# A change to a kernel

A Trainium2 kernel in raw Bass. Each change is traced through the code before it is run; then its result is given, and at the end why.

## The inputs

From the reference program:

~~~python
D_MODEL = 1024
BATCH = 1
SEQ = 2048
DEPTH = 1
DEC_BATCH = 8
DEC_SEQ = 16
PAST_LEN = 128
CHUNK = 64
D_MIX = D_MODEL
D_A = D_MIX // 2
D_B = D_MIX - D_A
N_GROUPS_A = 4
GROUP_DIM_A = D_A // N_GROUPS_A
GMLP_CHUNK = 128
N_HEADS_B = 8
HEAD_DIM_B = D_B // N_HEADS_B
LEFT_CHUNKS = 8
BAND = (LEFT_CHUNKS + 1) * CHUNK
MAX_REL = 128
N_REL = 2 * MAX_REL + 1
D_IN = 3 * D_A + 4 * D_B
ALPHA = (2 * DEPTH) ** 0.25
BETA = (8 * DEPTH) ** -0.25
LN_EPS = 1e-5
kernel_name = "hybrid_gmlp_bandattn_stream_step"
_drawn_inputs = setup_inputs
def setup_inputs(seed: int = 0) -> dict:
    key = jax.random.key(seed)
    ks = jax.random.split(key, 13)
    kv_past = min(LEFT_CHUNKS * CHUNK, PAST_LEN)
    def nrm(k, shape):
        return jax.random.normal(k, shape, jnp.float32)
    return {
        'x_prompt': nrm(ks[0], (BATCH, SEQ, D_MODEL)),
        'x_sample': nrm(ks[1], (DEC_BATCH, DEC_SEQ, D_MODEL)),
        'cache_k': nrm(ks[2], (DEPTH, DEC_BATCH, kv_past, N_HEADS_B, HEAD_DIM_B)),
        'cache_v': nrm(ks[3], (DEPTH, DEC_BATCH, kv_past, N_HEADS_B, HEAD_DIM_B)),
        'w_in': nrm(ks[4], (DEPTH, D_MODEL, D_IN)) * (D_MODEL ** -0.5),
        'w_sgu': nrm(ks[5], (DEPTH, N_GROUPS_A, GMLP_CHUNK, GMLP_CHUNK)) * (GMLP_CHUNK ** -0.5),
        'b_sgu': 1.0 + 0.1 * nrm(ks[6], (DEPTH, N_GROUPS_A, GMLP_CHUNK)),
        'ln_v_g': 1.0 + 0.1 * nrm(ks[7], (DEPTH, D_A)),
        'ln_v_b': 0.02 * nrm(ks[8], (DEPTH, D_A)),
        'rel_bias': 0.2 * nrm(ks[9], (DEPTH, N_HEADS_B, N_REL)),
        'w_out': nrm(ks[10], (DEPTH, D_MIX, D_MODEL)) * (D_MIX ** -0.5 * BETA),
        'ln_g': 1.0 + 0.1 * nrm(ks[11], (DEPTH, D_MODEL)),
        'ln_b': 0.02 * nrm(ks[12], (DEPTH, D_MODEL)),
    }
def setup_inputs(seed=0):
    import zlib
    import numpy as np
    out = dict(_drawn_inputs(seed))
    spreads = {}
    factors = {'b_sgu': 4.051, 'ln_v_b': 2.957, 'rel_bias': 8.0, 'ln_b': 2.906}
    for name, (base, spread) in spreads.items():
        noise = np.random.default_rng([zlib.crc32(name.encode()), seed]).standard_normal(out[name].shape)
        drawn = base * np.exp(spread * noise) if base else spread * noise
        out[name] = __import__('jax').numpy.asarray(drawn.astype(out[name].dtype))
    for name, factor in factors.items():
        out[name] = (out[name] * factor).astype(out[name].dtype)
    return out
~~~

## The kernel

This version passes the check below. Parts that the changes do not touch are left out, as marked.

~~~python
import numpy as np
import concourse.bass as bass
from concourse import mybir
from contextlib import ExitStack
P = 128
D = 1024
KC = D // P
SEQ = 2048
SB, SN = 8, 16
T = SEQ + SB * SN
TILES = T // P
PTILES = SEQ // P
GRP = 4
HD = 64
HEADS = 8
PAST = 128
SKEYS = PAST + SN
WIN = 640
CLIP = 128
REL = 6 * P
KEEP = 512
NEAR = 320
CHUNKS = [(0, 512), (512, 512), (1024, 384), (1408, 384), (1792, 384)]
NCH = len(CHUNKS)
PIECES = [(0, k0, k0 + 1) for k0 in range(KC)] + [(c, k0, k0 + 2) for c in range(1, NCH) for k0 in range(0, KC, 2)]
PIECES_OF = [[m for m, (c, _, _) in enumerate(PIECES) if c == n] for n in range(NCH)]
ALPHA = 2.0 ** 0.25
EPS = 1e-5
QSCALE = -(HD ** -0.5)
MASKED = 3.0e38
KR = 6
TAIL = 4
IDLE_PRODUCTS = 9
GROUPS = [("z", 0), ("z", 1)] + [("va", g) for g in range(GRP)]
# ... lines 35 to 37 left out
NGROUPS = len(GROUPS)
SINGLE = range(6, 24)
V_FIRST = 24
SLOT = [4, None, 0, 1, 2, 3, 4, 0, 1, 2, 3, 4, 0, 1, 2, 3, 4, 0, 1, 2, 0, 1, 3, 4, 0, 1, 2, 3]
LOADED_BEFORE = [SLOT[2:i].count(s) for i, s in enumerate(SLOT)]
LOADS_IN = {i: [i + 2] for i in SINGLE}
LOADS_IN.update({6: [7, 8], 22: [24, 25, 26], 23: [27]})
SPLITS_IN = {(i, 2): [i + 1] for i in SINGLE}
SPLITS_IN.update({(23, 0): [24], (23, 1): [25], (23, 2): [26], (23, 3): [27]})
V_EARLY = 12
def projections():
    events = [("chunk", i, c) for c in range(NCH) for i in range(2)]
    events += [("va", t) for t in range(TILES)]
    events += [("chunk", i, c) for i in SINGLE for c in range(NCH)]
    return events + [("v", t) for t in range(TILES)]
EVENTS = projections()
DONE = {event: n + 1 for n, event in enumerate(EVENTS)}
# ... lines 55 to 64 left out
BANK, BANK_USED = banks()
def stores():
    place, count, turn = {}, [0] * 4, 0
# ... lines 68 to 81 left out
STAGED, STORES = stores()
OPENING_STORES = [len(range(s, 2 * NCH, 4)) for s in range(4)]
STORES_BEFORE_V = [STORES[0], STORES[1], STAGED["v", 0][0][1], STAGED["v", 1][0][1]]
def counted(kinds):
    out = {}
    for event in EVENTS:
        if event[0] == "chunk" and GROUPS[event[1]][0] in kinds:
            out[event] = len(out) + 1
    return out
HANDED = counted(("z", "za", "q", "k"))
U_COUNT = counted(("u",))
ZA_COUNT = counted(("za",))
def key_tiles(t):
    return min(t, 4) + 1
UNITS = [(t, p) for t in range(PTILES) for p in range(GRP)]
NU = len(UNITS)
def turned_copies(u):
    n = key_tiles(UNITS[u][0])
    return (n > 4) + (2 if u % 2 and n >= 4 else 1)
def before(count):
    out = [0]
    for u in range(NU):
        out.append(out[-1] + count(u))
    return out
COPIES_BEFORE = before(turned_copies)
TURNED_BEFORE = before(lambda u: 4 if key_tiles(UNITS[u][0]) > 4 else 2)
V_CYCLES = TILES - V_EARLY
CYCLES = V_CYCLES + 2 * TILES
START = [V_CYCLES + 2 * n for n in range(TILES)]
STORE = [START[n] + (3 if n < TILES - TAIL else 2) for n in range(TILES)]
X_LOAD = [V_CYCLES, V_CYCLES] + [STORE[n - 2] for n in range(2, TILES)]
POOL_TILES = TILES - TAIL
SLOTS = 6
STREAM_IN = [V_CYCLES + 2 + 2 * b for b in range(SB)]
def at_cycle(cycle, later):
    return [b for b in range(SB) if STREAM_IN[b] + later == cycle]
def key_runs(t):
    if t == 2:
        return [(0, 1, 0), (0, 3, P)]
    if t < 4:
        return [(0, t + 1, 0)]
    first = (t - 4) % KR
    n = min(5, KR - first)
    n = 3 if n == 5 else n
    return [(first, n, 512 - n * P), ((first + n) % KR, 5 - n, 512)]
def score_columns(t):
    return (key_runs(t)[0][2], 512 if t == 2 else key_tiles(t) * P)
def skewed(s_skew, heads, queries, past, keys):
    first = WIN - 1 - past
    flat = s_skew.rearrange("h i m -> h (i m)")[heads, first:first + queries * REL]
    return flat.rearrange("h (i m) -> i h m", m=REL)[:, :, 0:keys]
def hybrid_stream_step(nc, x, x_t, w_all, w_o, w_sgu, b_sgu, ln_v_g, ln_v_b, rel_rev, ln_g, ln_b,
                       cache_k, cache_v, y_out, v_all, k_tail, gv_out):
    f32, f32r = mybir.dt.float32, mybir.dt.float32r
    ALU = mybir.AluOpType
    ACT = mybir.ActivationFunctionType
    ctx = ExitStack()
    with ctx:
        def dram(name, shape, dt=f32):
            return nc.dram_tensor(name, shape, dt).ap()
        def sem(name):
            return ctx.enter_context(nc.semaphore(name))
# ... lines 144 to 151 left out
        def at(name, offset, shape, dt=f32):
            return nc.alloc_sbuf_tensor_at(name, [P, *shape], dt, offset=base + offset)
        x_at = [2 * KC * 4 * t0 for t0, _ in CHUNKS]
# ... lines 155 to 161 left out
        u_at, here = here, here + 4 * T
# ... lines 163 to 176 left out
        ident = at("ident", here + 4096, [P])
# ... lines 178 to 181 left out
        slab = ctx.enter_context(nc.sbuf_tensor("slab", [P, (here + base - nc.sbuf_base) // 4], f32))
        q = [at(f"q{s}", x_at[0] + 4096 * s, [2 * GRP, P], f32r) for s in range(2)]
        k = at("k", x_at[0] + 8192, [2 * GRP, KR * P], f32r)
        bias = at("bias", x_at[1], [2 * NEAR + HEADS * NEAR])
        prob = [at(f"prob{s}", x_at[1] + 12800 + 2560 * s if s < 5 else u_at + 5120, [WIN]) for s in range(SLOTS)]
        pt = [at("pt0", x_at[1] + 27136, [10, P]), at("pt1", u_at, [10, P])]
        low, den, rden = (at(name, x_at[1] + 32256 + 64 * j, [SLOTS + 1]) for j, name in enumerate(("low", "den", "rden")))
        stats_o = at("stats_o", x_at[1] + 32448, [12])
# ... lines 190 to 208 left out
        pts, prob_s = at("pts", st_at, [2, P]), at("prob_s", st_at + 1024, [SKEYS])
        ysb = at("ysb", st_at + 4096, [GRP, P])
        vnew = at("vnew", st_at + 6144, [512])
        s_out = ctx.enter_context(nc.psum_tensor("s_out", [P, 3, 512], f32))
        s_one = ctx.enter_context(nc.psum_tensor("s_one", [P, 2, 512], f32))
        pt_both = ctx.enter_context(nc.psum_tensor("pt_ps", [P, 2, 8, HD], f32))
        o_ps = ctx.enter_context(nc.psum_tensor("o_ps", [P, 512], f32))
        s_ps = [s_out[:, 0:2].rearrange("p a b -> p (a b)"), s_one[:].rearrange("p a b -> p (a b)")]
        out_ps = s_out[:, 2]
        fifth_ps = s_out[:, 1:3, P:2 * P]
        bank = [s_ps[0][:, 0:512], s_ps[0][:, 512:1024], s_ps[1][:, 0:512], s_ps[1][:, 512:1024],
                pt_both[:, 0].rearrange("p g t -> p (g t)")]
        mix_ps = [o_ps[:], out_ps]
        const_ready = sem("const_ready")
        zeroed = sem("zeroed")
        par_loaded = sem("par_loaded")
# ... lines 225 to 269 left out
        biased = sem("biased")
# ... lines 271 to 273 left out
        turned = sem("turned")
        pt_copied = sem("pt_copied")
# ... lines 276 to 280 left out
        out_read = sem("out_read")
# ... lines 282 to 303 left out
        s_turned = sem("s_turned")
        s_copied = sem("s_copied")
# ... lines 306 to 309 left out
        def w_high(i):
            return big_w[:, 0] if SLOT[i] is None else ring[:, SLOT[i], 0]
        def w_low(i):
            return big_w[:, 1] if SLOT[i] is None else ring[:, SLOT[i], 1]
        def w_raw(i):
            return big_raw[:] if SLOT[i] is None else raw[SLOT[i]][:]
        def piece(m):
            c, k0, k1 = PIECES[m]
            return c, (slice(None), slice(k0, k1), slice(None))
        def slot(unit, h):
            return (2 * unit + h) % SLOTS
        def out_bank(half):
            return s_ps[0][:, 0:512] if V_CYCLES + half > NU // 2 and half % 2 else out_ps
        def out_free(half):
            return half - 1 if V_CYCLES + half > NU // 2 else half
        def has_fifth(unit):
            return 0 <= unit < NU and key_tiles(UNITS[unit][0]) > 4
        def closes_tile(unit):
            return 0 <= unit < NU and UNITS[unit][1] == GRP - 1
        block = ctx.enter_context(nc.Block())
        @block.sync
        def _(sp):
            for m in range(len(PIECES)):
                c, held = piece(m)
                t0, n = CHUNKS[c]
                sp.dma_start(x_raw[c][held], x_t[:, held[1], t0:t0 + n]).then_inc(x_loaded[m], 16)
            def store_chunk(i, c):
                kind, g = GROUPS[i]
# ... lines 338 to 356 left out
            def load_mixb(m):
                g, c = divmod(m, NCH)
                t0, n = CHUNKS[c]
                sp.dma_start(mixb[m % 2][:, 0:n], s_mix[g, :, t0:t0 + n]).then_inc(mixb_loaded[m % 2], 16)
# ... lines 361 to 403 left out
            def store_v(t):
                (s, _), (b, used) = STAGED["v", t][0], BANK["v", t]
                sp.wait_ge(evac[b], used + 1)
                sp.dma_start(v_all[t * P:t * P + P, :], st[s][:]).then_inc(st_stored[s], 16)
# ... lines 408 to 412 left out
            def load_v(t):
                s, before = STAGED["v", t][0]
                sp.wait_ge(st_stored[s], 16 * (before + 1))
                sp.dma_start(v[t % KR][:], v_all[t * P:t * P + P, :]).then_inc(v_loaded[t % 2], 16)
            def load_z(t):
                sp.dma_start(z[t % 2][:], s_z[:, :, t * P:t * P + P].rearrange("g c t -> c g t")).then_inc(z_loaded[t % 2], 16)
            def load_y(n):
                if n >= 2:
                    sp.wait_ge(out_done, 2 * n - 2)
                sp.dma_start(yr[n % 2][:, 0:GRP, :], s_y[:, :, n * P:n * P + P].rearrange("k c t -> c k t")).then_inc(y_loaded[n % 2], 16)
            def load_x(n):
                if n >= 2:
                    sp.wait_ge(r_stored[n % 2], 16 * (n // 2))
                sp.dma_start(r[n % 2][:], x[n * P:n * P + P, :]).then_inc(r_loaded[n % 2], 16)
            def load_wo(j):
                h, k0 = j // 4, 2 * (j % 4)
                sp.dma_start(wo_raw[h][:, k0:k0 + 2, :], w_o[h, :, k0:k0 + 2, :]).then_inc(wo_loaded[j], 16)
            def load_keys(b):
                sp.dma_start(kt[:, :, 0:PAST], cache_k[b, :, :, :]).then_inc(k_loaded, 16)
            def load_values(b):
                sp.dma_start(vc[:], cache_v[b, :, :]).then_inc(vs_loaded, 16)
                sp.dma_start(vnew[0:SN, :], v_all[SEQ + b * SN:SEQ + b * SN + SN, :]).then_inc(vs_loaded, 16)
# ... lines 435 to 450 left out
            for cycle in range(CYCLES + 2):
# ... lines 452 to 458 left out
                    load_z(1)
                if 1 <= cycle < V_CYCLES:
                    store_v(V_EARLY + cycle - 1)
                if cycle == START[0] - 3:
                    sp.wait_ge(proj_done, DONE["v", 13])
                    for j in range(4):
                        load_wo(j)
# ... lines 466 to 596 left out
        def _(act):
            def load_z_w(i, j):
                k_j = slice(2 * j, 2 * j + 2)
                act.dma_start(w_raw(i)[:, k_j, :], w_all[i, :, k_j, :]).then_inc(z_w_loaded[i][j], 16)
            def z_high(i, j):
                k_j = slice(2 * j, 2 * j + 2)
                act.wait_ge(z_w_loaded[i][j], 16)
                nc.scalar.activation(w_high(i)[:, k_j, :], w_raw(i)[:, k_j, :], ACT.Copy).then_inc(z_w_high, 1)
            def load_w(i):
                act.dma_start(w_raw(i), w_all[i, :, :, :]).then_inc(w_loaded[SLOT[i]], 16)
            def high(i):
                act.wait_ge(w_loaded[SLOT[i]], 16 * LOADED_BEFORE[i] + 16)
                nc.scalar.activation(w_high(i), w_raw(i), ACT.Copy).then_inc(wh_done, 1)
# ... lines 610 to 648 left out
            def copy_v(t):
                (s, stored), (b, _) = STAGED["v", t][0], BANK["v", t]
                act.wait_ge(proj_done, DONE["v", t])
                act.wait_ge(st_stored[s], 16 * stored)
                nc.scalar.activation(st[s][:], bank[b], ACT.Copy).then_inc(evac[b], 1)
# ... lines 654 to 696 left out
            def copy_turned(unit):
                if not 0 <= unit < NU:
                    return
                n = key_tiles(UNITS[unit][0])
                if n > 4:
                    act.wait_ge(turned, TURNED_BEFORE[unit] + 2)
                    held = pt[unit % 2][:, 8:10, :].rearrange("p g (h t) -> p h g t", h=2)
                    nc.scalar.activation(held, fifth_ps.rearrange("p h (g t) -> p h g t", g=2), ACT.Copy).then_inc(pt_copied, 1)
                act.wait_ge(turned, TURNED_BEFORE[unit + 1])
                if unit == 1:
                    act.wait_ge(ya_full, GRP * NCH)
                m = min(8, 2 * n)
                at_m = [slice(0, 4), slice(4, 8)] if unit % 2 and n >= 4 else [slice(0, m)]
                for blocks in at_m:
                    held = pt[unit % 2][:, blocks, :].rearrange("p g (h t) -> p h g t", h=2)
                    nc.scalar.activation(held, pt_both[:, :, blocks, :], ACT.Copy).then_inc(pt_copied, 1)
            def exponent(unit, h):
                if not 0 <= unit < NU:
                    return
                n = score_columns(UNITS[unit][0])[1]
                s = slot(unit, h)
                act.wait_ge(biased, 2 * unit + h + 1)
                nc.scalar.activation(prob[s][:, 0:n], prob[s][:, 0:n], ACT.Exp, bias=low[:, s:s + 1], scale=-1.0,
                                     accum_out=den[:, s:s + 1]).then_inc(expd, 1)
            def stream_exponent(b):
                act.wait_ge(s_biased, b + 1)
                nc.scalar.activation(prob_s[:], prob_s[:], ACT.Exp, bias=low[:, SLOTS:SLOTS + 1], scale=-1.0,
                                     accum_out=den[:, SLOTS:SLOTS + 1]).then_inc(s_expd, 1)
            def place_stream(b):
                at_b = slice(b * SN, b * SN + SN)
                if b == 0:
                    act.wait_ge(qd_zero, 1)
                else:
                    act.wait_ge(s_scored, b)
                nc.scalar.activation(kt[:, :, PAST:SKEYS], ks[:, :, at_b], ACT.Copy).then_inc(q_ready, 1)
                nc.scalar.activation(qd[0:HD, :, 0:SN], qs[0:HD, :, at_b], ACT.Copy).then_inc(q_ready, 1)
                nc.scalar.activation(qd[HD:P, :, SN:2 * SN], qs[HD:P, :, at_b], ACT.Copy).then_inc(q_ready, 1)
            def copy_stream(b):
                if b == 0:
                    act.wait_ge(st_stored[0], 16 * STORES[0])
                else:
                    act.wait_ge(s_weighed, b)
                act.wait_ge(s_turned, 2 * (b + 1))
                past, new = (pt_both[:, half].rearrange("p g t -> p (g t)")[:, 0:P] for half in range(2))
                nc.scalar.activation(pts[:, 0, :], past, ACT.Copy).then_inc(s_copied, 1)
                nc.scalar.activation(pts[0:SN, 1, :], new[0:SN], ACT.Copy).then_inc(s_copied, 1)
            def keep_sums(b):
                act.wait_ge(s_weighed, b + 1)
                nc.scalar.activation(so[:], o_ps[:, 0:P], ACT.Copy).then_inc(so_kept, 1)
            def y_high_part(n):
                act.wait_ge(y_loaded[n % 2], 16 * (n // 2 + 1))
                if n < PTILES:
                    act.wait_ge(gated, n + 1)
                    nc.scalar.activation(yh[n % 2][:], yr[n % 2][:], ACT.Copy).then_inc(y_high, 1)
                else:
                    act.wait_ge(ys_ready, 2 * SB)
                    nc.scalar.activation(yh[n % 2][:, GRP:KC, :], ysb[:], ACT.Copy)
                    nc.scalar.activation(yh[n % 2][:, 0:GRP, :], yr[n % 2][:, 0:GRP, :], ACT.Copy).then_inc(y_high, 1)
            def centre(n):
                act.wait_ge(shifted, n + 1)
                nc.scalar.activation(r[n % 2][:], r[n % 2][:], ACT.Identity, bias=shift[n % 2][:],
                                     scale=rstd[n % 2][:]).then_inc(centred, 1)
            for cycle in range(CYCLES):
                copy_turned(2 * cycle - 3)
                exponent(2 * cycle - 1, 0)
                copy_turned(2 * cycle - 2)
                exponent(2 * cycle - 1, 1)
                for h in range(2):
                    exponent(2 * cycle, h)
                for b in at_cycle(cycle, 0):
                    stream_exponent(b)
                if 1 <= cycle < V_CYCLES:
                    copy_v(V_EARLY + cycle - 1)
                for n in range(TILES):
                    if START[n] - 2 == cycle:
                        y_high_part(n)
                for b in at_cycle(cycle, 2):
                    keep_sums(b)
                for n in range(POOL_TILES):
                    if START[n] + 2 == cycle:
                        centre(n)
                for b in at_cycle(cycle, -1):
                    place_stream(b)
                for b in at_cycle(cycle, 1):
                    copy_stream(b)
                if cycle == V_CYCLES - 1:
                    copy_v(V_EARLY + cycle)
        @block.vector
        def _(dve):
# ... lines 786 to 790 left out
            def low_part(i):
                dve.wait_ge(wh_done, i - 1)
                nc.vector.tensor_tensor(w_low(i), w_raw(i), w_high(i).bitcast(f32),
                                        ALU.subtract).then_inc(w_ready, 1)
# ... lines 795 to 904 left out
            def add_stream_bias(b):
                if b == 0:
                    dve.wait_ge(sbias_loaded, 16 * HEADS)
                    dve.wait_ge(st_stored[0], 16 * STORES[0])
                else:
                    dve.wait_ge(s_turned, 2 * b)
                dve.wait_ge(s_scored, b + 1)
                dve.nop(nofuse=True)
                nc.vector.tensor_tensor_reduce(out=prob_s[:], in0=s_ps[0][:, 0:SKEYS], in1=sbias[:], scale=1.0,
                                               scalar=MASKED, op0=ALU.add, op1=ALU.min,
                                               accum_out=low[:, SLOTS:SLOTS + 1]).then_inc(s_biased, 1)
            def normalise(unit, h):
                if not 0 <= unit < NU:
                    return
                t, _ = UNITS[unit]
                lo, n = P if t == 2 else 0, score_columns(t)[1]
                s, count = slot(unit, h), 2 * unit + h + 1
                dve.wait_ge(expd, count)
                nc.vector.reciprocal(rden[:, s:s + 1], den[:, s:s + 1]).then_inc(rden_ready, 1)
                dve.wait_ge(rden_ready, count)
                nc.vector.tensor_scalar(prob[s][:, lo:n], prob[s][:, lo:n], rden[:, s:s + 1], None,
                                        ALU.mult).then_inc(normed, 1)
            def normalise_stream(b):
                dve.wait_ge(s_expd, b + 1)
                nc.vector.reciprocal(rden[:, SLOTS:SLOTS + 1], den[:, SLOTS:SLOTS + 1]).then_inc(s_rden_ready, 1)
                dve.wait_ge(s_rden_ready, b + 1)
                nc.vector.tensor_scalar(prob_s[:], prob_s[:], rden[:, SLOTS:SLOTS + 1], None, ALU.mult).then_inc(s_normed, 1)
            def gate(t):
                dve.wait_ge(z_loaded[t % 2], 16 * (t // 2 + 1))
                if t >= 2:
                    dve.wait_ge(out_done, 2 * t - 2)
                dve.wait_ge(weighed, GRP * (t + 1))
                nc.vector.scalar_tensor_tensor(out=yr[t % 2][:, GRP:KC, :],
                                               in0=o_ps[:].rearrange("p (g t) -> p g t", g=GRP), scalar=0.5,
                                               in1=z[t % 2][:], op0=ALU.mult, op1=ALU.mult).then_inc(gated, 1)
            def gate_stream(b):
                at_b = slice(b * SN, b * SN + SN)
                dve.wait_ge(zs_loaded, 16)
                if b == 0:
                    dve.wait_ge(st_stored[2], 16 * STORES[2])
                dve.wait_ge(so_back, b + 1)
                o = o_ps[:, P:2 * P].rearrange("p (g t) -> p g t", g=GRP)
                for h in range(2):
                    rows = slice(HD * h, HD * h + HD)
                    nc.vector.scalar_tensor_tensor(out=ysb[rows, :, at_b], in0=o[rows, :, SN * h:SN * h + SN],
                                                   scalar=0.5, in1=zs[rows, :, at_b], op0=ALU.mult,
                                                   op1=ALU.mult).then_inc(ys_ready, 1)
            def residual(n, h):
                at_h = slice(512 * h, 512 * h + 512)
                if h == 0:
                    dve.wait_ge(r_loaded[n % 2], 16 * (n // 2 + 1))
                dve.wait_ge(out_done, 2 * n + h + 1)
                nc.vector.scalar_tensor_tensor(out=r[n % 2][:, at_h], in0=r[n % 2][:, at_h], scalar=ALPHA,
                                               in1=out_bank(2 * n + h), op0=ALU.mult, op1=ALU.add).then_inc(out_read, 1)
            def statistics(n, h):
                at_h = slice(512 * h, 512 * h + 512)
                dve.wait_ge(out_read, 2 * n + h + 1)
                nc.vector.bn_stats(stats_o[:, 6 * h:6 * h + 6], r[n % 2][:, at_h]).then_inc(half_stats, 1)
# ... lines 963 to 969 left out
            def finish(n):
# ... lines 971 to 976 left out
                for part in range(2):
                    at_d = slice(D // 2 * part, D // 2 * (part + 1))
                    nc.vector.scalar_tensor_tensor(out=r[n % 2][:, at_d], in0=r[n % 2][:, at_d], scalar=rstd[n % 2][:],
                                                   in1=offset[:, at_d], op0=ALU.mult, op1=ALU.add).then_inc(last_ready, 1)
            def biases(unit):
                if unit < NU:
                    for h in range(2):
                        add_bias(unit, h)
            def y_low_part(n):
                dve.wait_ge(y_high, n + 1)
                if n < PTILES:
                    nc.vector.tensor_tensor(yl[n % 2][:], yr[n % 2][:], yh[n % 2][:].bitcast(f32),
                                            ALU.subtract).then_inc(y_split, 1)
                else:
                    nc.vector.tensor_tensor(yl[n % 2][:, GRP:KC, :], ysb[:], yh[n % 2][:, GRP:KC, :].bitcast(f32), ALU.subtract)
                    nc.vector.tensor_tensor(yl[n % 2][:, 0:GRP, :], yr[n % 2][:, 0:GRP, :],
                                            yh[n % 2][:, 0:GRP, :].bitcast(f32), ALU.subtract).then_inc(y_split, 1)
            for cycle in range(CYCLES):
                biases(2 * cycle)
                if closes_tile(2 * cycle - 3):
                    gate(UNITS[2 * cycle - 3][0])
                for b in at_cycle(cycle, 0):
                    add_stream_bias(b)
                for n in range(TILES):
                    if START[n] - 1 == cycle:
                        y_low_part(n)
                for unit in (2 * cycle - 1, 2 * cycle):
                    for h in range(2):
                        normalise(unit, h)
                for b in at_cycle(cycle, 0):
                    normalise_stream(b)
                n, h = divmod(cycle - V_CYCLES, 2)
                if n >= 0:
                    residual(n, h)
                for b in at_cycle(cycle, 2):
                    gate_stream(b)
                biases(2 * cycle + 1)
                if n >= 0:
# ... lines 1015 to 1020 left out
        def _(pe):
# ... lines 1022 to 1036 left out
            def project_tile(kind, t, k0, k1):
                b, used = BANK[kind, t]
                c = max(n for n in range(NCH) if CHUNKS[n][0] <= t * P)
                cols = slice(t * P - CHUNKS[c][0], t * P - CHUNKS[c][0] + P)
                if k0 == 0:
                    if t == 0:
                        pe.wait_ge(w_ready, (6 if kind == "va" else NGROUPS) - 2)
                    if used:
                        pe.wait_ge(evac[b], used)
                out = bank[b].rearrange("p (g t) -> p g t", g=GRP)
                for kc in range(k0, k1):
                    for a, (xx, side) in enumerate(((xh[c], 0), (xh[c], 1), (xl[c], 0))):
                        last = nc.tensor.matmul(out, xx[:, kc, cols], ring[:, 0:GRP, side, kc, :],
                                                start=kc == 0 and a == 0, stop=kc == KC - 1 and a == 2)
                if k1 == KC:
                    last.then_inc(proj_done, 1)
# ... lines 1053 to 1094 left out
            def scores(unit):
                if unit >= NU:
                    return
                t, p = UNITS[unit]
                if p == 0:
                    pe.wait_ge(qk_loaded[t % 2], 32 * (t // 2 + 1))
                if unit == 0:
                    for b in (0, 2):
                        pe.wait_ge(evac[b], BANK_USED[b])
                if (t, p) == (4, 0):
                    for b in (1, 3):
                        pe.wait_ge(evac[b], BANK_USED[b])
                if unit > 0:
                    pe.wait_ge(biased, 2 * unit)
                if has_fifth(unit - 3):
                    pe.wait_ge(pt_copied, COPIES_BEFORE[unit - 3] + 1)
                for b in at_cycle(unit // 2, 0):
                    if unit % 2:
                        pe.wait_ge(s_biased, b + 1)
                runs = key_runs(t)
                for first, count, at_c in runs:
                    for i, (a, c) in enumerate(((0, 0), (0, 1), (1, 0))):
                        for h in range(2):
                            rows = slice(HD * h, HD * h + HD)
                            last = nc.tensor.matmul(s_ps[h][:, at_c:at_c + count * P], q[t % 2][rows, a * GRP + p, :],
                                                    k[rows, c * GRP + p, first * P:(first + count) * P],
                                                    start=i == 0, stop=i == 2)
                            if i == 2 and first == runs[-1][0] and at_c == runs[-1][2]:
                                last.then_inc(scored, 1)
            def stream_scores(b, cycle):
                pe.wait_ge(k_loaded, 16 * (b + 1))
                pe.wait_ge(q_ready, 3 * (b + 1))
                pe.wait_ge(biased, min(4 * cycle + 1, 2 * NU))
                for p in range(GRP):
                    last = nc.tensor.matmul(s_ps[0][2 * SN * p:2 * SN * (p + 1), 0:SKEYS], qd[:, p, :], kt[:, p, :],
                                            start=True, stop=True)
                last.then_inc(s_scored, 1)
            def turn(unit, halves_out):
                if not 0 <= unit < NU:
                    return
                t, _ = UNITS[unit]
                nk = key_tiles(t)
                pe.wait_ge(normed, 2 * unit + 2)
                if has_fifth(unit):
                    pe.wait_ge(biased, min(2 * (unit + 2) + 1, 2 * NU))
                    pe.wait_ge(out_read, halves_out)
                    for h in range(2):
                        for half in range(2):
                            rows = slice(HD * half, HD * half + HD)
                            last = nc.tensor.transpose(fifth_ps[:, half, HD * h:HD * h + HD],
                                                       prob[slot(unit, h)][rows, 4 * P:5 * P], ident[rows, rows])
                            if h == 1:
                                last.then_inc(turned, 1)
                if unit == 0:
                    pe.wait_ge(evac[4], BANK_USED[4])
                else:
                    pe.wait_ge(pt_copied, COPIES_BEFORE[unit])
                for b in at_cycle((unit + 1) // 2, 1):
                    if unit % 2:
                        pe.wait_ge(s_copied, 2 * (b + 1))
                lo, blocks = P if t == 2 else 0, min(8, 2 * nk)
                for i in range(blocks):
                    b, h = i // 2, i % 2
                    for half in range(2):
                        rows = slice(HD * half, HD * half + HD)
                        last = nc.tensor.transpose(pt_both[:, half, i, :], prob[slot(unit, h)][rows, lo + b * P:lo + (b + 1) * P],
                                                   ident[rows, rows])
                        if i == blocks - 1:
                            last.then_inc(turned, 1)
            def turn_stream(b, cycle):
                pe.wait_ge(s_normed, b + 1)
                pe.wait_ge(pt_copied, COPIES_BEFORE[2 * cycle - 1])
                past, new = (pt_both[:, half].rearrange("p g t -> p (g t)")[:, 0:P] for half in range(2))
                nc.tensor.transpose(past, prob_s[:, 0:PAST], ident[:]).then_inc(s_turned, 1)
                nc.tensor.transpose(new[0:SN], prob_s[:, PAST:SKEYS], ident[:]).then_inc(s_turned, 1)
            def weigh(unit):
                if not 0 <= unit < NU:
                    return
                t, p = UNITS[unit]
                nk = key_tiles(t)
                if p == 0:
                    if t:
                        pe.wait_ge(gated, t)
                    else:
                        pe.wait_ge(mixed, TILES)
                    streams = len([b for b in range(SB) if STREAM_IN[b] + 2 <= 2 * t + 1])
                    if streams:
                        pe.wait_ge(ys_ready, 2 * streams)
                    pe.wait_ge(v_loaded[t % 2], 16 * (t // 2 + 1))
                pe.wait_ge(pt_copied, COPIES_BEFORE[unit] + (nk > 4) + 1)
                for b in range(nk):
                    if b == 2:
                        pe.wait_ge(pt_copied, COPIES_BEFORE[unit + 1])
                    for h in range(2):
                        last = nc.tensor.matmul(o_ps[64 * h:64 * h + 64, p * P:(p + 1) * P],
                                                v[(t + 1 - nk + b) % KR][:, p * P + 64 * h:p * P + 64 * h + 64],
                                                pt[unit % 2][:, 2 * b + h, :], start=b == 0, stop=b == nk - 1,
                                                skip_group_check=True)
                last.then_inc(weighed, 1)
            def weigh_stream(b, cycle):
                pe.wait_ge(s_copied, 2 * (b + 1))
                pe.wait_ge(gated, (cycle - 1) // 2)
                pe.wait_ge(vs_loaded, 32 * (b + 1))
                for src, vals in ((pts[:, 0, :], vc), (pts[0:SN, 1, :], vnew)):
                    n = PAST if vals is vc else SN
                    for g in range(GRP):
                        cols = slice(2 * SN * g, 2 * SN * (g + 1))
                        last = nc.tensor.matmul(o_ps[cols, 0:P], src[:, cols], vals[0:n, g * P:(g + 1) * P],
                                                start=vals is vc, stop=vals is vnew, skip_group_check=True,
                                                tile_position=(0, 2 * SN * g))
                last.then_inc(s_weighed, 1)
            def turn_back(b):
                pe.wait_ge(so_kept, b + 1)
                nc.tensor.transpose(o_ps[:, P:2 * P], so[:], ident[:]).then_inc(so_back, 1)
            def project_out(n, h, c0, c1):
                if h == 0 and c0 == 0:
                    pe.wait_ge(y_split, n + 1)
                if n == 0:
                    pe.wait_ge(wo_done, 4 * h + c1 // 2)
                half = 2 * n + h
                if c0 == 0:
                    if half:
                        pe.wait_ge(out_read, out_free(half))
                    else:
                        pe.wait_ge(mixed, TILES)
                for c in range(c0, c1):
                    for a, (y, w) in enumerate(((yh, wo_h), (yh, wo_l), (yl, wo_h))):
                        last = nc.tensor.matmul(out_bank(half), y[n % 2][:, c, :], w[h][:, c, :],
                                                start=c == 0 and a == 0, stop=c == KC - 1 and a == 2)
                if c1 == KC:
                    last.then_inc(out_done, 1)
            def middle(cycle):
                if cycle < V_CYCLES:
                    project_tile("v", V_EARLY + cycle, 0, KC if cycle == V_CYCLES - 1 else KC // 2)
                    return
                n, h = divmod(cycle - V_CYCLES, 2)
                if has_fifth(2 * cycle - 2):
                    pe.wait_ge(pt_copied, COPIES_BEFORE[2 * cycle - 2] + 1)
                project_out(n, h, 0, 4)
                for b in at_cycle(cycle, 2):
                    weigh_stream(b, cycle)
                project_out(n, h, 4, 8)
            for cycle in range(CYCLES):
                halves_out = cycle - V_CYCLES
                scores(2 * cycle)
                weigh(2 * cycle - 3)
                turn(2 * cycle - 2, halves_out)
                for b in at_cycle(cycle, 0):
                    stream_scores(b, cycle)
                middle(cycle)
                for b in at_cycle(cycle, 1):
                    turn_stream(b, cycle)
                for b in at_cycle(cycle, 2):
                    turn_back(b)
                scores(2 * cycle + 1)
                weigh(2 * cycle - 2)
                turn(2 * cycle - 1, halves_out + 1)
                if cycle < V_CYCLES - 1:
                    project_tile("v", V_EARLY + cycle, KC // 2, KC)
def lay_out(x_prompt, x_sample, cache_k, cache_v, w_in, w_sgu, b_sgu, ln_v_g, ln_v_b, rel_bias, w_out, ln_g, ln_b):
    c = np.ascontiguousarray
    w_in, w_out = np.asarray(w_in)[0], np.asarray(w_out)[0]
    x = np.concatenate([np.asarray(x_prompt).reshape(SEQ, D), np.asarray(x_sample).reshape(SB * SN, D)])
    base = {"u": 0, "va": 512, "za": 1024, "q": 1536, "k": 2048, "v": 2560, "z": 3072}
    groups = [w_in[:, base[kind] + g * P:base[kind] + g * P + P] for kind, g in GROUPS]
    w_all = np.stack([g.reshape(KC, P, P).transpose(1, 0, 2) for g in groups])
    return {
        "x": c(x),
        "x_t": c(x.T.reshape(KC, P, T).transpose(1, 0, 2)),
        "w_all": c(w_all),
        "w_o": c(w_out.reshape(KC, P, 2, 512).transpose(2, 1, 0, 3)),
        "w_sgu": c(np.asarray(w_sgu)[0].transpose(2, 0, 1)), "b_sgu": c(np.asarray(b_sgu).reshape(-1)),
        "ln_v_g": c(np.asarray(ln_v_g)[0]), "ln_v_b": c(np.asarray(ln_v_b)[0]),
        "rel_rev": c(np.asarray(rel_bias)[0][:, ::-1]),
        "ln_g": c(np.asarray(ln_g)[0]), "ln_b": c(np.asarray(ln_b)[0]),
        "cache_k": c(np.asarray(cache_k).reshape(SB, PAST, GRP, P).transpose(0, 3, 2, 1)),
        "cache_v": c(np.asarray(cache_v).reshape(SB, PAST, HEADS * HD)),
    }
def kernel(x_prompt, x_sample, cache_k, cache_v, w_in, w_sgu, b_sgu, ln_v_g, ln_v_b, rel_bias, w_out, ln_g, ln_b):
# ... lines 1274 to 1278 left out
    args = {n: nc.dram_tensor(n, a.shape, mybir.dt.from_np(a.dtype), kind="ExternalInput").ap()
            for n, a in arrays.items()}
    outs = {"y_out": (T, D), "v_all": (T, HEADS * HD), "k_tail": (GRP, P, T - SEQ + KEEP), "gv_out": (SB * SN, 512)}
    for n, shape in outs.items():
        args[n] = nc.dram_tensor(n, shape, mybir.dt.float32, kind="ExternalOutput").ap()
# ... lines 1284 to 1293 left out
~~~

## The check

Each version is built for the chip and then run in the instruction-level simulator with its race detector on. The run must end, and the outputs must be finite and agree with the reference within bounds. A version can fail by a data race, a semaphore race, a deadlock, NaN or inf, wrong values, a read of memory that it has not written, or a refusal by the build. The simulator fills memory that was never written with NaN and refuses most reads of bytes that still belong to an earlier tile. The race detector takes semaphore waits and drains, with what follows from them, as order. Queue order serves between TensorE's matmuls and transposes, except in the row-tile case below; on another engine it does not order a compute instruction's write after an earlier compute instruction's read, whatever the distance. It also counts as data races, when nothing orders them, two engines on one PSUM bank and 32-partition quadrant, reads included; two matmuls from different row tiles of one tiling mode into one bank and quadrant; and two Pool instructions in which different Q7 cores both read or both write the same 16 partitions, the cores being counted from each operand's start partition. A wait on an engine's compute instruction covers its earlier compute instructions. Most reads of SBUF or PSUM bytes last written under another tensor's name are refused, padding included.

## Change 1, to the kernel above

~~~diff
--- before.py
+++ after.py
@@ -44,7 +44,7 @@
 LOADS_IN.update({6: [7, 8], 22: [24, 25, 26], 23: [27]})
 SPLITS_IN = {(i, 2): [i + 1] for i in SINGLE}
 SPLITS_IN.update({(23, 0): [24], (23, 1): [25], (23, 2): [26], (23, 3): [27]})
-V_EARLY = 12
+V_EARLY = 13
 def projections():
     events = [("chunk", i, c) for c in range(NCH) for i in range(2)]
     events += [("va", t) for t in range(TILES)]
@@ -96,23 +96,22 @@
 UNITS = [(t, p) for t in range(PTILES) for p in range(GRP)]
 NU = len(UNITS)
 def turned_copies(u):
-    n = key_tiles(UNITS[u][0])
-    return (n > 4) + (2 if u % 2 and n >= 4 else 1)
+    return 2 if key_tiles(UNITS[u][0]) > 4 else 1
 def before(count):
     out = [0]
     for u in range(NU):
         out.append(out[-1] + count(u))
     return out
 COPIES_BEFORE = before(turned_copies)
-TURNED_BEFORE = before(lambda u: 4 if key_tiles(UNITS[u][0]) > 4 else 2)
+TURNED_BEFORE = before(lambda u: 2 * turned_copies(u))
 V_CYCLES = TILES - V_EARLY
 CYCLES = V_CYCLES + 2 * TILES
 START = [V_CYCLES + 2 * n for n in range(TILES)]
 STORE = [START[n] + (3 if n < TILES - TAIL else 2) for n in range(TILES)]
 X_LOAD = [V_CYCLES, V_CYCLES] + [STORE[n - 2] for n in range(2, TILES)]
 POOL_TILES = TILES - TAIL
-SLOTS = 6
-STREAM_IN = [V_CYCLES + 2 + 2 * b for b in range(SB)]
+SLOTS = 4
+STREAM_IN = [V_CYCLES + 3 + 2 * b for b in range(SB)]
 def at_cycle(cycle, later):
     return [b for b in range(SB) if STREAM_IN[b] + later == cycle]
 def key_runs(t):
@@ -183,7 +182,7 @@
         q = [at(f"q{s}", x_at[0] + 4096 * s, [2 * GRP, P], f32r) for s in range(2)]
         k = at("k", x_at[0] + 8192, [2 * GRP, KR * P], f32r)
         bias = at("bias", x_at[1], [2 * NEAR + HEADS * NEAR])
-        prob = [at(f"prob{s}", x_at[1] + 12800 + 2560 * s if s < 5 else u_at + 5120, [WIN]) for s in range(SLOTS)]
+        prob = [at(f"prob{s}", x_at[1] + 12800 + 2560 * s, [WIN]) for s in range(SLOTS)]
         pt = [at("pt0", x_at[1] + 27136, [10, P]), at("pt1", u_at, [10, P])]
         low, den, rden = (at(name, x_at[1] + 32256 + 64 * j, [SLOTS + 1]) for j, name in enumerate(("low", "den", "rden")))
         stats_o = at("stats_o", x_at[1] + 32448, [12])
@@ -209,16 +208,15 @@
         pts, prob_s = at("pts", st_at, [2, P]), at("prob_s", st_at + 1024, [SKEYS])
         ysb = at("ysb", st_at + 4096, [GRP, P])
         vnew = at("vnew", st_at + 6144, [512])
-        s_out = ctx.enter_context(nc.psum_tensor("s_out", [P, 3, 512], f32))
-        s_one = ctx.enter_context(nc.psum_tensor("s_one", [P, 2, 512], f32))
+        s_all = ctx.enter_context(nc.psum_tensor("s_ps", [P, 4, 512], f32))
         pt_both = ctx.enter_context(nc.psum_tensor("pt_ps", [P, 2, 8, HD], f32))
         o_ps = ctx.enter_context(nc.psum_tensor("o_ps", [P, 512], f32))
-        s_ps = [s_out[:, 0:2].rearrange("p a b -> p (a b)"), s_one[:].rearrange("p a b -> p (a b)")]
-        out_ps = s_out[:, 2]
-        fifth_ps = s_out[:, 1:3, P:2 * P]
+        out_ps = ctx.enter_context(nc.psum_tensor("out_ps", [P, 512], f32))
+        s_ps = [s_all[:, 2 * h:2 * h + 2].rearrange("p a b -> p (a b)") for h in range(2)]
+        fifth_ps = s_all[:, 1:4:2, P:2 * P]
         bank = [s_ps[0][:, 0:512], s_ps[0][:, 512:1024], s_ps[1][:, 0:512], s_ps[1][:, 512:1024],
                 pt_both[:, 0].rearrange("p g t -> p (g t)")]
-        mix_ps = [o_ps[:], out_ps]
+        mix_ps = [o_ps, out_ps]
         const_ready = sem("const_ready")
         zeroed = sem("zeroed")
         par_loaded = sem("par_loaded")
@@ -319,7 +317,7 @@
         def slot(unit, h):
             return (2 * unit + h) % SLOTS
         def out_bank(half):
-            return s_ps[0][:, 0:512] if V_CYCLES + half > NU // 2 and half % 2 else out_ps
+            return s_ps[0][:, 0:512] if V_CYCLES + half > NU // 2 and half % 2 else out_ps[:]
         def out_free(half):
             return half - 1 if V_CYCLES + half > NU // 2 else half
         def has_fifth(unit):
@@ -459,7 +457,7 @@
                     load_z(1)
                 if 1 <= cycle < V_CYCLES:
                     store_v(V_EARLY + cycle - 1)
-                if cycle == START[0] - 3:
+                if cycle == 1:
                     sp.wait_ge(proj_done, DONE["v", 13])
                     for j in range(4):
                         load_wo(j)
@@ -706,10 +704,8 @@
                 if unit == 1:
                     act.wait_ge(ya_full, GRP * NCH)
                 m = min(8, 2 * n)
-                at_m = [slice(0, 4), slice(4, 8)] if unit % 2 and n >= 4 else [slice(0, m)]
-                for blocks in at_m:
-                    held = pt[unit % 2][:, blocks, :].rearrange("p g (h t) -> p h g t", h=2)
-                    nc.scalar.activation(held, pt_both[:, :, blocks, :], ACT.Copy).then_inc(pt_copied, 1)
+                held = pt[unit % 2][:, 0:m, :].rearrange("p g (h t) -> p h g t", h=2)
+                nc.scalar.activation(held, pt_both[:, :, 0:m, :], ACT.Copy).then_inc(pt_copied, 1)
             def exponent(unit, h):
                 if not 0 <= unit < NU:
                     return
@@ -737,9 +733,8 @@
                 else:
                     act.wait_ge(s_weighed, b)
                 act.wait_ge(s_turned, 2 * (b + 1))
-                past, new = (pt_both[:, half].rearrange("p g t -> p (g t)")[:, 0:P] for half in range(2))
-                nc.scalar.activation(pts[:, 0, :], past, ACT.Copy).then_inc(s_copied, 1)
-                nc.scalar.activation(pts[0:SN, 1, :], new[0:SN], ACT.Copy).then_inc(s_copied, 1)
+                nc.scalar.activation(pts[:, 0, :], s_ps[0][:, 0:P], ACT.Copy).then_inc(s_copied, 1)
+                nc.scalar.activation(pts[0:SN, 1, :], s_ps[1][0:SN, 0:P], ACT.Copy).then_inc(s_copied, 1)
             def keep_sums(b):
                 act.wait_ge(s_weighed, b + 1)
                 nc.scalar.activation(so[:], o_ps[:, 0:P], ACT.Copy).then_inc(so_kept, 1)
@@ -757,28 +752,28 @@
                 nc.scalar.activation(r[n % 2][:], r[n % 2][:], ACT.Identity, bias=shift[n % 2][:],
                                      scale=rstd[n % 2][:]).then_inc(centred, 1)
             for cycle in range(CYCLES):
-                copy_turned(2 * cycle - 3)
-                exponent(2 * cycle - 1, 0)
                 copy_turned(2 * cycle - 2)
-                exponent(2 * cycle - 1, 1)
                 for h in range(2):
                     exponent(2 * cycle, h)
-                for b in at_cycle(cycle, 0):
-                    stream_exponent(b)
                 if 1 <= cycle < V_CYCLES:
                     copy_v(V_EARLY + cycle - 1)
                 for n in range(TILES):
-                    if START[n] - 2 == cycle:
+                    if START[n] - 1 == cycle:
                         y_high_part(n)
-                for b in at_cycle(cycle, 2):
-                    keep_sums(b)
                 for n in range(POOL_TILES):
                     if START[n] + 2 == cycle:
                         centre(n)
                 for b in at_cycle(cycle, -1):
                     place_stream(b)
+                for b in at_cycle(cycle, 2):
+                    keep_sums(b)
                 for b in at_cycle(cycle, 1):
                     copy_stream(b)
+                copy_turned(2 * cycle - 1)
+                for b in at_cycle(cycle, 0):
+                    stream_exponent(b)
+                for h in range(2):
+                    exponent(2 * cycle + 1, h)
                 if cycle == V_CYCLES - 1:
                     copy_v(V_EARLY + cycle)
         @block.vector
@@ -992,22 +987,23 @@
                     nc.vector.tensor_tensor(yl[n % 2][:, 0:GRP, :], yr[n % 2][:, 0:GRP, :],
                                             yh[n % 2][:, 0:GRP, :].bitcast(f32), ALU.subtract).then_inc(y_split, 1)
             for cycle in range(CYCLES):
-                biases(2 * cycle)
                 if closes_tile(2 * cycle - 3):
                     gate(UNITS[2 * cycle - 3][0])
-                for b in at_cycle(cycle, 0):
-                    add_stream_bias(b)
+                biases(2 * cycle)
+                for h in range(2):
+                    normalise(2 * cycle - 1, h)
+                for b in at_cycle(cycle, 1):
+                    normalise_stream(b)
+                for h in range(2):
+                    normalise(2 * cycle, h)
                 for n in range(TILES):
                     if START[n] - 1 == cycle:
                         y_low_part(n)
-                for unit in (2 * cycle - 1, 2 * cycle):
-                    for h in range(2):
-                        normalise(unit, h)
-                for b in at_cycle(cycle, 0):
-                    normalise_stream(b)
                 n, h = divmod(cycle - V_CYCLES, 2)
                 if n >= 0:
                     residual(n, h)
+                for b in at_cycle(cycle, 0):
+                    add_stream_bias(b)
                 for b in at_cycle(cycle, 2):
                     gate_stream(b)
                 biases(2 * cycle + 1)
@@ -1106,13 +1102,15 @@
                         pe.wait_ge(evac[b], BANK_USED[b])
                 if unit > 0:
                     pe.wait_ge(biased, 2 * unit)
-                if has_fifth(unit - 3):
-                    pe.wait_ge(pt_copied, COPIES_BEFORE[unit - 3] + 1)
-                for b in at_cycle(unit // 2, 0):
-                    if unit % 2:
+                if unit % 2:
+                    for b in at_cycle(unit // 2, 0):
                         pe.wait_ge(s_biased, b + 1)
+                    for b in at_cycle(unit // 2, 1):
+                        pe.wait_ge(s_copied, 2 * (b + 1))
                 runs = key_runs(t)
                 for first, count, at_c in runs:
+                    if at_c == 512 and has_fifth(unit - 2):
+                        pe.wait_ge(pt_copied, COPIES_BEFORE[unit - 2] + 1)
                     for i, (a, c) in enumerate(((0, 0), (0, 1), (1, 0))):
                         for h in range(2):
                             rows = slice(HD * h, HD * h + HD)
@@ -1124,20 +1122,19 @@
             def stream_scores(b, cycle):
                 pe.wait_ge(k_loaded, 16 * (b + 1))
                 pe.wait_ge(q_ready, 3 * (b + 1))
-                pe.wait_ge(biased, min(4 * cycle + 1, 2 * NU))
+                pe.wait_ge(biased, 4 * cycle + 2)
                 for p in range(GRP):
                     last = nc.tensor.matmul(s_ps[0][2 * SN * p:2 * SN * (p + 1), 0:SKEYS], qd[:, p, :], kt[:, p, :],
                                             start=True, stop=True)
                 last.then_inc(s_scored, 1)
-            def turn(unit, halves_out):
+            def turn(unit):
                 if not 0 <= unit < NU:
                     return
                 t, _ = UNITS[unit]
                 nk = key_tiles(t)
                 pe.wait_ge(normed, 2 * unit + 2)
                 if has_fifth(unit):
-                    pe.wait_ge(biased, min(2 * (unit + 2) + 1, 2 * NU))
-                    pe.wait_ge(out_read, halves_out)
+                    pe.wait_ge(biased, min(2 * (unit + 2), 2 * NU))
                     for h in range(2):
                         for half in range(2):
                             rows = slice(HD * half, HD * half + HD)
@@ -1149,9 +1146,6 @@
                     pe.wait_ge(evac[4], BANK_USED[4])
                 else:
                     pe.wait_ge(pt_copied, COPIES_BEFORE[unit])
-                for b in at_cycle((unit + 1) // 2, 1):
-                    if unit % 2:
-                        pe.wait_ge(s_copied, 2 * (b + 1))
                 lo, blocks = P if t == 2 else 0, min(8, 2 * nk)
                 for i in range(blocks):
                     b, h = i // 2, i % 2
@@ -1163,10 +1157,9 @@
                             last.then_inc(turned, 1)
             def turn_stream(b, cycle):
                 pe.wait_ge(s_normed, b + 1)
-                pe.wait_ge(pt_copied, COPIES_BEFORE[2 * cycle - 1])
-                past, new = (pt_both[:, half].rearrange("p g t -> p (g t)")[:, 0:P] for half in range(2))
-                nc.tensor.transpose(past, prob_s[:, 0:PAST], ident[:]).then_inc(s_turned, 1)
-                nc.tensor.transpose(new[0:SN], prob_s[:, PAST:SKEYS], ident[:]).then_inc(s_turned, 1)
+                pe.wait_ge(biased, 4 * cycle + 2)
+                nc.tensor.transpose(s_ps[0][:, 0:P], prob_s[:, 0:PAST], ident[:]).then_inc(s_turned, 1)
+                nc.tensor.transpose(s_ps[1][0:SN, 0:P], prob_s[:, PAST:SKEYS], ident[:]).then_inc(s_turned, 1)
             def weigh(unit):
                 if not 0 <= unit < NU:
                     return
@@ -1181,10 +1174,8 @@
                     if streams:
                         pe.wait_ge(ys_ready, 2 * streams)
                     pe.wait_ge(v_loaded[t % 2], 16 * (t // 2 + 1))
-                pe.wait_ge(pt_copied, COPIES_BEFORE[unit] + (nk > 4) + 1)
+                pe.wait_ge(pt_copied, COPIES_BEFORE[unit + 1])
                 for b in range(nk):
-                    if b == 2:
-                        pe.wait_ge(pt_copied, COPIES_BEFORE[unit + 1])
                     for h in range(2):
                         last = nc.tensor.matmul(o_ps[64 * h:64 * h + 64, p * P:(p + 1) * P],
                                                 v[(t + 1 - nk + b) % KR][:, p * P + 64 * h:p * P + 64 * h + 64],
@@ -1228,27 +1219,24 @@
                     project_tile("v", V_EARLY + cycle, 0, KC if cycle == V_CYCLES - 1 else KC // 2)
                     return
                 n, h = divmod(cycle - V_CYCLES, 2)
-                if has_fifth(2 * cycle - 2):
-                    pe.wait_ge(pt_copied, COPIES_BEFORE[2 * cycle - 2] + 1)
                 project_out(n, h, 0, 4)
+                project_out(n, h, 4, 8)
+            for cycle in range(CYCLES):
+                turn(2 * cycle - 2)
+                scores(2 * cycle)
+                middle(cycle)
+                for b in at_cycle(cycle, 0):
+                    stream_scores(b, cycle)
                 for b in at_cycle(cycle, 2):
                     weigh_stream(b, cycle)
-                project_out(n, h, 4, 8)
-            for cycle in range(CYCLES):
-                halves_out = cycle - V_CYCLES
-                scores(2 * cycle)
-                weigh(2 * cycle - 3)
-                turn(2 * cycle - 2, halves_out)
-                for b in at_cycle(cycle, 0):
-                    stream_scores(b, cycle)
-                middle(cycle)
                 for b in at_cycle(cycle, 1):
                     turn_stream(b, cycle)
+                turn(2 * cycle - 1)
                 for b in at_cycle(cycle, 2):
                     turn_back(b)
                 scores(2 * cycle + 1)
                 weigh(2 * cycle - 2)
-                turn(2 * cycle - 1, halves_out + 1)
+                weigh(2 * cycle - 1)
                 if cycle < V_CYCLES - 1:
                     project_tile("v", V_EARLY + cycle, KC // 2, KC)
 def lay_out(x_prompt, x_sample, cache_k, cache_v, w_in, w_sgu, b_sgu, ln_v_g, ln_v_b, rel_bias, w_out, ln_g, ln_b):
~~~

### Trace

**Step 1. Hunks in order.**
- V_EARLY 12→13, so V_CYCLES=17−13=4 and CYCLES=38.
- `turned_copies` becomes 2 or 1, and TURNED_BEFORE is twice that.
- SLOTS 6→4. STREAM_IN gets +3, so it is 7, 9, …, 21.
- `prob` loses the u_at slot.
- PSUM: `s_out`/`s_one` become `s_all` (4 banks) plus a separate `out_ps`; `fifth_ps` moves to banks 1 and 3 of `s_all`; `mix_ps` holds tensors.
- `out_bank` uses `out_ps[:]`. SP loads wo at `cycle == 1`.
- ACT: one main copy per unit in `copy_turned`; `copy_stream` reads `s_ps`; the cycle is reordered.
- DVE: the cycle is reordered.
- PE: the waits of `scores`, `stream_scores`, `turn`, `turn_stream` and `weigh` change; `middle` loses its `pt_copied` wait; the cycle is reordered.

**Step 2. PSUM space and names.** 4 (`s_all`) + 2 (`pt_both`) + 1 (`o_ps`) + 1 (`out_ps`) = 8 banks, which fits. The views `s_ps[h]` cover banks 2h and 2h+1. Is `mix_ps` holding tensors a fault? `mix` is left out, and nothing printed contradicts it.

**Step 3. The v tiles.** `middle` projects tiles 13..16 at cycles 0..3, the last one whole. ACT copies 13, 14, 15 at cycles 1..3, then 16 at the end of cycle 3. SP stores 13..15 at cycles 1..3. `cycle == 1` equals START[0]−3 = 4−3, and v13 finishes on PE at the end of cycle 0. The contents of `banks` and the store of v16 are left out. No wait is seen to be unreachable.

**Step 4. Copy counts.** `turn` increments `turned` twice for the fifth block and twice for the rest, so 4 or 2, which equals `2 * turned_copies`. ACT now makes one fifth copy and one main copy. Unit 16 (t=4) gives 2 and unit 0 gives 1. `weigh` waits on COPIES_BEFORE[unit + 1], the unit's whole set. The counts agree.

**Step 5. Four prob slots.** Unit u now shares slots with u−2. PE runs `turn(2 * cycle - 2)` before `scores(2 * cycle)`, and `turn(2 * cycle - 1)` before `scores(2 * cycle + 1)`. A wait for unit u's scores therefore covers the transposes of u−2. `add_bias` is partly left out, but it must read those scores. For den: `exponent(u)` waits for `biased` of u, and DVE issues `normalise(u-2)` before `biases(u)` for both parities, so the old den has been read. For rden: reciprocal(u) waits for `expd`, which follows `biased` of u and so follows the older multiply. These close.

**Step 6. pt buffers.** `copy_turned(u)` waits on `turned`, whose transposes PE issues after `weigh(u-2)` (end of the previous cycle). Order holds for both parities.

**Step 7. Streams.** Take b=0.
- Cycle 7: `stream_scores` waits `biased` 30, which is unit 14, bias made early in DVE cycle 7. `add_stream_bias` follows, and `scores(15)` waits `s_biased` 1.
- Cycle 8: `normalise_stream`, then `turn_stream` with `biased` 34 (unit 16) writes banks 0 and 2. `copy_stream` reads them, and `scores(17)` waits `s_copied` 2. `turn(15)` between them has no fifth; later streams' fifths use banks 1 and 3.
- Cycle 9: `weigh_stream` waits `gated` 4. Tile 3 is gated at DVE cycle 2·3+3=9, its weighing having ended in PE cycle 8. Then come `keep_sums`, `turn_back` and `gate_stream`; `weigh(16)` waits `ys_ready` 2, since 9 <= 2·4+1.

No cycle of waits, and `o_ps` readers are each waited for.

**Step 8. y parts.** `gate(n)` runs in DVE cycle 2n+3; `y_high_part(n)` and `y_low_part(n)` in cycle START[n]−1=2n+3; `project_out` in 2n+4. Of DVE, `y_high_part(n)` itself waits, for n < 16, only for the gate at the head of the same cycle. No hang.

**Step 9. Fifth block against the scores.** `fifth_ps` is columns 128:256 of banks 1 and 3. `turn(u)` waits `biased` `2 * (unit + 2)`, so unit u+1's scores have been read. After it, `scores(u+2)` waits `pt_copied` COPIES_BEFORE[u]+1 before its run at 512. At cycle 9: `turn(16)`, `scores(18)` waits for the fifth of 16, `turn(17)`, `scores(19)` waits for the fifth of 17. Each fifth write is therefore separated from the previous fifth copy only by that wait inside `scores`. The `pe.wait_ge(pt_copied, COPIES_BEFORE[unit])` in `turn` stands after the fifth transposes, so it does not guard them.

**Step 10. The last trip.** What replaces that wait when there are no scores? At cycle 32, `turn(62)` writes banks 1 and 3. `scores(64)` returns at `if unit >= NU`. `middle(32)` runs `project_out(14, 0, …)`: it waits `y_split` 15, done in DVE cycle 31 from ACT's cycle 31, and `out_read` with out_free(28)=28 (4+28 > 32 is false), done in DVE cycle 31. No stream is left, as STREAM_IN ends at 21.

Then `turn(63)` waits `normed` 128 and `biased` 128. `normed` 128 needs `expd` 128, from `exponent(63)`, the tail of ACT cycle 31. ACT's `copy_turned(62)` opens cycle 32, later in its queue, so that wait does not cover it.

`turn(63)` then transposes into the same `fifth_ps` bytes that `copy_turned(62)` reads with
`nc.scalar.activation(held, fifth_ps.rearrange(...), ACT.Copy).then_inc(pt_copied, 1)`.

The removed lines in `middle`, `if has_fifth(2 * cycle - 2): pe.wait_ge(pt_copied, COPIES_BEFORE[2 * cycle - 2] + 1)`, gave exactly this order: unit 62 at cycle 32. Nothing printed in the PE loop now supplies it.

**Step 11. Other tail places.** `out_bank` for half 29 onward uses bank 0; the last fifth copies use banks 1 and 3, so no clash. out_free(30)=29 covers half 28 in `out_ps`. `turn(62)` itself is safe, because `scores(63)` waited for the fifth of 61.

**Step 12. Weighing.** The one unordered pair found is PE's fifth transposes of unit 63 against ScalarE's fifth copy of unit 62, same bytes and same banks. The Trainium skill's PSUM page says that a TensorE write and a ScalarE read of one bank and quadrant must be kept apart by semaphores, since the hardware does not arbitrate. The missing order exists on every schedule, so a detector that follows waits is expected to report it even if timing spares the values. No earlier hang or bad read is visible. The forecast is a data race near the end of the run.

Verdict before the run: it fails with a data race (chance of passing: 10 in 100).

### Result

The version failed with a data race.

~~~text
PsumBankConflict: PSUM bank conflict (core 0): PE WRITE(s_ps) and the earlier Activation READ(s_ps) both use PSUM bank 1, partitions 0-31, and nothing orders them: the earlier instruction is Activation instruction #563 and engine PE is only synchronized with Activation instructions through #562.
Prior Instruction I-2371 : ACT Activation wait:S[turned]>=218 out=[dt.float32@pt0_104_set+1024:[[1280, 128], [64, 2], [128, 2], [1, 64]]] in=[dt.float32@s_ps_set+640:[[2048, 128], [1024, 2], [1, 128]], 0, 1, 0] func=ActivationFunctionType.Copy  update:S[pt_copied]++1
Current Instruction I-11561 :  PE Matmult wait:S[biased]>=128 out=[dt.float32@s_ps_set+640:[[2048, 128], [1, 64]]] in=[dt.float32@ident_89_set:[[128, 64], [1, 64]], dt.float32@prob2_102_set+512:[[640, 64], [1, 128]]] start_tensor_calc=True stop_tensor_calc=True is_transpose=True tile_size=(64, 128) tile_position=(0, 0) 
~~~

## Trying a fix

Step 10 found this. I-2371, ScalarE's #563, is unit 62's fifth copy (218 = TURNED_BEFORE[62] + 2); I-11561 is unit 63's fifth transpose, waiting only `biased` 128. `turn` itself needs the `pt_copied` wait, because `scores(64)` returns early; there it guards every fifth write.

~~~diff
--- before.py
+++ after.py
@@ -1136,4 +1136,6 @@
                 if has_fifth(unit):
                     pe.wait_ge(biased, min(2 * (unit + 2), 2 * NU))
+                    if has_fifth(unit - 1):
+                        pe.wait_ge(pt_copied, COPIES_BEFORE[unit - 1] + 1)
                     for h in range(2):
                         for half in range(2):
~~~

For unit 63 the wait counts COPIES_BEFORE[62] + 1, the very copy in the message. Its transposes were issued in `turn(62)`, so ScalarE can reach it and no cycle of waits forms. For earlier units `scores(unit + 1)` already waited for that count. The remaining risk is a fault in cycles 32 to 37, or in left-out stores, that this stop hid. Chance of passing: 87 in 100.

The patched version passed the check.

The pass confirms that the reported pair was the fault and that the tail up to cycle 37 holds; the patched version was not run on a chip. The wait cures it with no excess order: units 17 to 62 already had it. `middle` could carry it too, so "`turn` itself needs" it is too strong.

"waiting only `biased` 128" is too narrow: `turn` also waits `normed` 128. "every fifth write" excepts unit 16, since unit 15 has no fifth block.

## Why change 1 failed

The deciding rule, stated in the check: two engines on one PSUM bank and quadrant need an order made of waits or drains, reads included.

In the passing kernel `middle(32)` supplied it for the last unit, waiting `COPIES_BEFORE[2 * cycle - 2] + 1` before `turn(63)`.

A chip is exposed too: the Trainium skill's PSUM page says that such a write and read at once raise a collision error and mostly spoil the read, and the bytes could be overwritten before they are copied.

The trace in hindsight. Step 10 decided it and step 9 prepared it; the counts in both, recounted, hold.

Step 9 overstates one thing: "only by that wait inside `scores`" holds for odd units. For an even unit, `weigh(2 * cycle - 1)` at the end of the previous cycle waits `COPIES_BEFORE[unit + 1]` of the unit it weighs, which also covers the previous fifth copy. Unit 63 is odd, and `weigh(62)` comes after `turn(63)`, so the verdict stands.

Step 11's "half 29 onward uses bank 0" holds for the odd halves; even halves stay in `out_ps`, and its conclusion stands. Step 5 calls `add_bias` partly left out, but none of its body is printed.

The first run stopped at the pair and left the rest of the tail untested; the patched version ran to the end and showed no second fault. Steps 2, 3 and 5 touched left-out code (`mix`, `banks`, `stores`, `add_bias`), and that run bears out their conclusions for this check.

To carry over. When a wait is removed because a later stage's wait seems to cover it, run the loop's last trip: check whether that later stage still executes there, and whether the remaining wait stands before the write it must guard.
